# A change to a kernel

A Trainium2 kernel in raw Bass. Each change is traced through the code before it is run; then its result is given, and at the end why.

## The inputs

From the reference program:

~~~python
D_MODEL = 1024
BATCH = 1
SEQ = 256
DEPTH = 1
A_HEADS = 8
A_HEAD_DIM = 128
IDX_HEADS = 8
IDX_DIM = 64
TOPK_MAX = 256
Q_BLOCK = 128
REL_BUCKETS = 32
REL_MAX_DIST = 128
B_HEADS = 8
B_HEAD_DIM = D_MODEL // B_HEADS
B_CHUNK = 64
C_HEADS = 4
C_QK_DIM = 256
C_V_DIM = 512
C_CHUNK = 128
N_GROUPS = 4
EXPERTS_PER_GROUP = 8
N_EXPERTS = N_GROUPS * EXPERTS_PER_GROUP
EXPERT_TOPK = 2
D_EXPERT = 512
EPS = 1e-6
A_WIDTH = A_HEADS * A_HEAD_DIM
B_WIDTH = B_HEADS * B_HEAD_DIM
C_QK_WIDTH = C_HEADS * C_QK_DIM
C_V_WIDTH = C_HEADS * C_V_DIM
IN_SPLITS = (A_WIDTH, A_WIDTH, A_WIDTH, IDX_HEADS * IDX_DIM, IDX_DIM, IDX_HEADS,
             B_WIDTH, B_WIDTH, B_WIDTH, B_WIDTH,
             C_QK_WIDTH, C_QK_WIDTH, C_V_WIDTH, C_V_WIDTH,
             D_MODEL, D_MODEL, D_MODEL)
N_IN = sum(IN_SPLITS)
DEPTH_2 = 2
N_A = DEPTH_2 // 2
N_B = DEPTH_2 - N_A
D_FF = ((8 * D_MODEL // 3 + 127) // 128) * 128
FFN_RES_SCALE = 0.5
D_A = 2 * D_MODEL
CHUNK = 128
SGU_GROUPS = 8
def setup_inputs(seed=0):
    out = dict(first_inputs(seed))
    for name, value in second_inputs(seed + 1).items():
        if name != "x":
            out[name + "_2"] = value
    return out
def setup_inputs(seed=0):
    import zlib
    import numpy as np
    out = dict(_drawn_inputs(seed))
    spreads = {}
    factors = {'norm2_g': 2.765,
     'hgrn_norm_g': 4.145,
     'router_group_b': 64.0,
     'router_expert_b': 8.0,
     'ffn_norm_2': 3.866,
     'mix_norm_2': 3.916,
     'a_ln_g_2': 33.074,
     'a_ln_b_2': 32.238,
     'a_b_s_2': 4.81,
     'kv_norm_2': 20.349,
     'final_norm_2': 8.328}
    for name, (base, spread) in spreads.items():
        noise = np.random.default_rng([zlib.crc32(name.encode()), seed]).standard_normal(out[name].shape)
        drawn = base * np.exp(spread * noise) if base else spread * noise
        out[name] = jnp.asarray(drawn.astype(out[name].dtype))
    for name, factor in factors.items():
        out[name] = (out[name] * factor).astype(out[name].dtype)
    return out
~~~

## The kernel

This version passes the check below. Parts that the changes do not touch are left out, as marked.

~~~python
from contextlib import ExitStack
import numpy as np
import concourse.bass as bass
from concourse import mybir
F32 = mybir.dt.float32
F32R = mybir.dt.float32r
U32 = mybir.dt.uint32
I32 = mybir.dt.int32
ALU = mybir.AluOpType
ACT = mybir.ActivationFunctionType
AX = mybir.AxisListType.X
NR = 5
NH = 4
NQ = 8
EPS = 1e-6
LN_EPS = 1e-5
BIG = 1e30
# ... lines 18 to 22 left out
C_ID, C_ONE, C_J, C_SU, C_SL, C_UI, C_IOTA, C_CM = range(0, 1024, 128)
C_LV = 1024
# ... lines 25 to 28 left out
C_QM, C_RANK = 0, 4
# ... lines 30 to 41 left out
    def wait_ge(self, *key):
        if key not in self.at:
            assert self.dry, key
            return
        s, v = self.at[key]
        if self.past.get(id(s), 0) < v:
            self.past[id(s)] = v
            self.e.wait_ge(s.sem, v)
# ... lines 50 to 67 left out
        self.succ, self.final, self.raw, self.after = None, None, None, None
# ... lines 69 to 75 left out
        self.end, self.name, self.kind = info.get("end", False), info.get("name"), info.get("kind")
        self.width = info.get("width", 512)
        self.after = None
# ... lines 79 to 86 left out
def rv(ap):
    return ap.bitcast(F32R)
def v256(ap):
    return ap.rearrange("p (c n) -> p c n", n=256)
def build(nc, a, out, scr):
    with ExitStack() as ctx:
        base = (nc.sbuf_base + 31) // 32 * 32
        placed = [0]
        def mem(off, n):
            placed[0] += 1
            return nc.alloc_sbuf_tensor_at(f"m{placed[0]}", [128, n], F32, offset=base + 4 * off)[:, :]
        def hl(offh, offl, n):
            return rv(v256(mem(offh, n))), rv(v256(mem(offl, n)))
        bank = [ctx.enter_context(nc.psum_tensor(f"bank{i}", [128, 512], F32)) for i in range(8)]
# ... lines 101 to 110 left out
        slots = {("raw", i): mem(2048 * i, 2048) for i in range(NR)}
# ... lines 112 to 114 left out
        VT = mem(22144, 128)
        V2 = mem(22272, 32)
# ... lines 117 to 130 stand in the diff
        def tiny(n):
            o = top[0]
            top[0] += n
            assert top[0] <= 512
            return small[:, o:o + n]
        plan, G = [], {}
# ... lines 137 to 163 left out
        def plan_gemm2(name, W, kc, cols, evenodd=False):
            G[name] = []
            for g, c in enumerate(cols):
                for k0 in range(0, kc, 8):
                    ld = load(lambda r: r[:, 0:2048].rearrange("p (k n) -> p k n", n=256),
                              W[k0 * 128:(k0 + 8) * 128, c:c + 256].rearrange("(k p) n -> p k n", p=128))
                    for b in range(2):
                        v = ld.raw.rearrange("p (k n) -> p k n", n=256)
                        v = v[:, :, b:256:2] if evenodd else v[:, :, 128 * b:128 * b + 128]
                        G[name].append(Piece(plan, ld, v, 1024, name=name, g=g, b=b, k=k0,
                                             end=k0 + 8 == kc and (kc > 8 or b == 1)))
# ... lines 175 to 183 left out
        def expert_src(e, s):
# ... lines 185 to 191 stand in the diff
                                       for j in range(4)]
# ... lines 193 to 218 left out
        ld = load(lambda r: r[:, 0:576].rearrange("p (k n) -> p k n", n=72),
                  win[:, IK:IK + 72].rearrange("(k p) n -> p k n", p=128))
# ... lines 221 to 248 left out
        ld = load(lambda r: r.rearrange("p (k n) -> p k n", n=256), wkv[:, 0:256].rearrange("(k p) n -> p k n", p=128))
# ... lines 250 to 257 left out
        for p in plan:
            p.before = None
            if p.ada is None:
                p.slot = s % NH
                p.H, p.L = hs[p.slot][:, 0:p.n], ls[p.slot][:, 0:p.n]
# ... lines 263 to 273 stand in the diff
        flag, gw = tiny(1), tiny(8)
        vp, colp, g2p = tiny(24), tiny(16), tiny(8)
        ssq = tiny(4)
        bn, mv = tiny(48), tiny(4)
        ss1, ssr, ssf = tiny(2), tiny(2), [tiny(2) for _ in range(9)]
# ... lines 279 to 299 left out
        mg = mem(33312, 2048)
# ... lines 301 to 304 left out
        obT = hl(24864, 31264, 2048)
# ... lines 306 to 323 stand in the diff
        fin = [rv(mem(28960 + 512 * i, 512)) for i in range(4)]
# ... lines 325 to 360 left out
        rt = {k: tmp2(4) for k in ("g1", "g2", "Gh")}
# ... lines 362 to 403 left out
        where_is = {}
        def tensor(e, w):
            ticks = Ticks()
            holder, turn = {}, {"m": 0, "s": 0}
            def take(which, *key):
                if which in turn:
                    i = 4 * (which == "s") + turn[which] % 4
                    turn[which] += 1
                else:
                    i = which
                if i in holder:
                    w.wait_ge("taken", holder[i])
                holder[i] = key
                where_is[key] = i
                return bank[i]
            def full(ins, *key):
                then_inc(ins, f"full{where_is[key]}", ("full", key))
            def used(ins, p, *keys):
                then_inc(ins, "used", skey(p, "used"),
                         *[("full", k) for k in keys])
            def three(o, s, m, first, last, skip=False):
                e.matmul(o, s[0], m[0], start=first, stop=False, skip_group_check=skip)
                e.matmul(o, s[0], m[1], start=False, stop=False, skip_group_check=skip)
                return e.matmul(o, s[1], m[0], start=False, stop=last, skip_group_check=skip)
            def walk(name):
                for p in G[name]:
                    yield p
                    if p.end:
                        ticks.ended.add(p.name)
                    ticks.tick()
            def parts(p, o, n):
                return rv(p.H)[:, o:o + n], rv(p.L)[:, o:o + n]
# ... lines 436 to 466 left out
            def turn_pair(key, src, c, D=None):
                b = take("s", *key)
                for i in range(4):
                    v = src[:, i % 2, (c + i // 2) * 128:(c + i // 2 + 1) * 128]
                    o = b[:, 128 * i:128 * i + 128]
                    if D is None:
                        ins = e.transpose(o, v, K(C_ID))
                    else:
                        w.wait_ge(("f2" if key[0] == "kv" else key[0]) + "D", i % 2)
                        ins = e.matmul(o, v, D[:, 128 * (i % 2):128 * (i % 2) + 128], start=True, stop=True)
                full(ins, *key)
# ... lines 478 to 593 left out
            def retention():
                for h in range(4):
# ... lines 596 to 609 left out
                    w.wait_ge("taken", ("cd", h))
                    for i in range(2):
# ... lines 612 to 617 left out
                        full(ins, "co", h, i)
# ... lines 619 to 624 stand in the diff
            def slow_turn(name, src, key, chunks):
                w.wait_ge(*key)
                for c in range(0, chunks, 2):
# ... lines 628 to 696 stand in the diff
                                       start=i == 0, stop=i == 1)
# ... lines 698 to 704 left out
# ... lines 705 to 715 stand in the diff
                for i in range(2):
                    c = 2 * (s - 4) + i
                    w.wait_ge("taken", ("et", q))
                    for n in range(2):
                        for j, ld in enumerate(XL["set", q, s]):
                            w.wait_ge("ld", ld.n)
                            ins = e.matmul(b[n][32 * j:32 * j + 32, :], eT[q % 2][:, 128 * c + 32 * j:128 * c + 32 * j + 32],
                                           ld.raw[:, 1024 * i + 512 * n:1024 * i + 512 * n + 512], start=c == 0, stop=c == 3,
                                           skip_group_check=True)
                then_inc(ins, "ex_used", ("exu", q, s), ("full", ("ed", q)))
            def experts():
                for q in range(NQ):
# ... lines 728 to 731 left out
# ... lines 732 to 740 stand in the diff
# ... lines 741 to 747 left out
            def scatter(q):
                for t in range(2):
                    for n in range(2):
                        b = take(4 + n, "ey", q, t, n)
                        w.wait_ge("finL", q, n)
# ... lines 753 to 904 left out
            for p in walk("iw"):
                w.wait_ge(*skey(p, "L"))
# ... lines 907 to 930 left out
            ticks.spawn(slow_turn("ocT", oc.rearrange("p (t n) -> p t n", t=2), ("oc2",), 16))
# ... lines 932 to 938 stand in the diff
            held = dict(holder)
# ... lines 940 to 962 left out
            for p in walk("kk"):
                w.wait_ge(*skey(p, "L"))
# ... lines 965 to 979 left out
        def scalar(e, w):
            ticks = Ticks()
            split = [0]
            def inc(ins, what, *keys):
                then_inc(ins, "act_" + what, *keys)
            def taken(ins, *key, also=()):
                then_inc(ins, f"bank{where_is[key]}_act", ("taken", key), *also)
            def got(*key):
                w.wait_ge("full", key)
                return bank[where_is[key]]
# ... lines 990 to 1000 left out
            def walk(name):
                for p in G[name]:
                    ahead(p)
                    yield p
                    if p.end:
                        ticks.ended.add(p.name)
                    ticks.tick()
# ... lines 1008 to 1046 left out
            def split_high(name, T, src, key):
                w.wait_ge(*key)
                for i in range(2):
                    o = T[0].rearrange("p c n -> p (c n)")[:, 1024 * i:1024 * i + 1024]
                    inc(e.activation(o, src[:, 1024 * i:1024 * i + 1024], ACT.Copy), "split", (name + "H", i))
# ... lines 1052 to 1158 left out
            def branch(name):
                for i in range(4):
                    def ev_gate(p):
# ... lines 1162 to 1166 left out
                        elif name == "C":
# ... lines 1168 to 1185 stand in the diff
                    w.wait_ge("finf", q, n)
                    if q:
                        w.wait_ge("full", ("ey", q - 1, 1, 1))
                    inc(e.activation(fin[2 * n], sg if n else hgx, ACT.Copy), "moe", ("finH", q, n))
# ... lines 1190 to 1199 stand in the diff
                    b = got("et", q)
                    if q > 1:
                        w.wait_ge("exu", q - 2, 5)
                    taken(e.activation(eT[q % 2], b[:, :], ACT.Copy), "et", q)
                    hidden_high(q)
            def overflow():
# ... lines 1206 to 1209 left out
                for ex in range(32):
                    for t in range(2):
                        b = got("og", ex, 0, t)
                        if ex:
                            w.wait_ge("taken", ("og", ex - 1, 1, t))
                        taken(e.activation(osg[t], b[:, :], ACT.Silu), "og", ex, 0, t)
                    for t in range(2):
                        b = got("ot", ex, t)
                        if ex:
                            w.wait_ge("ovu", ex - 1, 5)
# ... lines 1220 to 1363 left out
            ticks.spawn(slow_turn("ocT", ocT, 16))
# ... lines 1365 to 1400 stand in the diff
                w.wait_ge("y", 7, t, 1)
# ... lines 1402 to 1441 left out
        def vector(e, w):
# ... lines 1443 to 1445 left out
            def inc(ins, what, *keys):
                then_inc(ins, "dve_" + what, *keys)
            def taken(ins, *key, also=()):
                then_inc(ins, f"bank{where_is[key]}_dve", ("taken", key), *also)
            def got(*key):
                w.wait_ge("full", key)
                return bank[where_is[key]]
            def then(ins):
                links[0] += 1
                then_inc(ins, "dve_chain", ("chain", links[0]))
                w.wait_ge("chain", links[0])
# ... lines 1457 to 1482 left out
            def walk(name):
                for p in G[name]:
                    ahead(p)
                    yield p
                    if p.end:
                        ticks.ended.add(p.name)
                    ticks.tick()
# ... lines 1490 to 1545 left out
            def split_low(name, T, src):
                for i in range(2):
                    w.wait_ge(name + "H", i)
                    H, L = [z.rearrange("p c n -> p (c n)")[:, 1024 * i:1024 * i + 1024] for z in T]
                    inc(e.tensor_tensor(L, src[:, 1024 * i:1024 * i + 1024], H.bitcast(F32), ALU.subtract), "split",
                        (name + "L", i))
# ... lines 1552 to 1686 left out
                    taken(e.tensor_tensor(A[:, 256:384], b[:, 256:384], dec[:, 0:128], ALU.mult), "cd", h)
# ... lines 1688 to 1697 left out
            def branch(name):
                for i in range(4):
                    def ev_out(p):
# ... lines 1701 to 1706 left out
                        if name == "A":
                            w.wait_ge("ob2")
                            taken(e.tensor_tensor(mg[:, 512 * i:512 * i + 512], s, b[:, :], ALU.mult), *key,
                                  also=[("bs", "A", i), ("mg", "A", i)])
# ... lines 1711 to 1730 stand in the diff
                                            op1=ALU.mult))
                w.wait_ge("colp", 9)
                inc(e.scalar_tensor_tensor(out=g2p, in0=colp[:, 8:16], scalar=1.0, in1=vp[:, 16:24], op0=ALU.add,
                                           op1=ALU.mult), "router", ("g2p",))
                w.wait_ge("router")
                inc(e.tensor_tensor(rWs, rW, cols[:, 16:24].unsqueeze(2).to_broadcast([128, 8, 36]), ALU.mult), "router",
                    ("rWs",))
# ... lines 1738 to 1745 stand in the diff
                s2 = ssq.rearrange("p (t g) -> p t g", g=2)
                inc(e.tensor_reduce(ssr, s2, AX, ALU.add), "route", ("rss",))
# ... lines 1748 to 1750 left out
                w.wait_ge("taken", ("rbias",))
# ... lines 1752 to 1755 left out
                w.wait_ge("taken", ("lg", 1))
# ... lines 1757 to 1771 stand in the diff
                then(ins)
                then(e.tensor_copy(R["m8"][:, :, 0:2], R["E"][:, :, 0:2]))
# ... lines 1774 to 1811 stand in the diff
                                      KX[:, C_QM:C_QM + 4].unsqueeze(1).to_broadcast([128, 8, 4]), ALU.mult), "gw")
                w.wait_ge("taken", ("gw",))
                inc(e.tensor_reduce(gw, R["gm"],
                                    AX, ALU.add), "route", ("gw",))
            def experts():
                w.wait_ge("gt", 11)
# ... lines 1818 to 1823 stand in the diff
                    w.wait_ge("sg", q)
                    w.wait_ge("gw")
                    if q:
                        w.wait_ge("full", ("et", q - 1))
                        w.wait_ge("finL", q - 1, 1)
# ... lines 1829 to 1981 left out
            taken(e.tensor_copy(V2[:, 8:17], b[:, 128:137]), "rows", also=[("vt",)])
# ... lines 1983 to 2049 left out
            ticks.spawn(slow_turn("ocT", ocT, 16))
# ... lines 2051 to 2067 stand in the diff
            when(e, w, overflow)
# ... lines 2069 to 2108 left out
        def gpsimd(e, w):
            ticks = Ticks()
            def inc(ins, what, *keys):
                then_inc(ins, "pool_" + what, *keys)
# ... lines 2113 to 2194 left out
                        inc(e.tensor_tensor(m, m, gs[name][:, o:o + n], ALU.add), "mg", ("mg", name, i, b), ("bs", name, i))
# ... lines 2196 to 2240 left out
            run("cv")
# ... lines 2242 to 2254 stand in the diff
            run("zu")
# ... lines 2256 to 2264 left out
        def sync(e, w):
            split = [0]
            fetched = set()
            def fetch(ld):
                if ld.prev:
                    w.wait_ge(*(ld.prev.release or skey(ld.prev.final, "L")))
                then_inc(e.dma_start(ld.dst(ld.raw), ld.src), f"ld_{ld.slot[0]}{ld.slot[1]}", ("ld", ld.n), by=16)
                fetched.add(ld.n)
            def ahead(p):
                while split[0] < reach(p):
                    q = plan[split[0]]
                    split[0] += 1
                    if q.load.final is q and q.load.succ and q.load.succ.n not in fetched:
                        fetch(q.load.succ)
# ... lines 2279 to 2282 left out
            def first(kind, n):
                return next(ld for ld in loads if ld.slot == (kind, n))
            def branch(name):
                for i in range(4):
# ... lines 2287 to 2289 left out
                    if g in (4, 10) and q:
                        kind = g // 2
                        if kind == 2:
                            w.wait_ge(*skey(G["Aw3"][-1], "used"))
                        else:
                            w.wait_ge("full", ("ocT", 7))
                        then_inc(e.dma_start(gt1 if kind == 2 else gt2, a["ada_b"][0][kind * 1024:(kind + 1) * 1024]
                                             .partition_broadcast(128)), f"gt_in{kind}", ("gt_b", kind), by=16)
                    if name == "C":
# ... lines 2299 to 2304 stand in the diff
                    for s in range(6):
# ... lines 2306 to 2312 left out
            then_inc(e.dma_start(KX, a["consts"][:, C_N:]), "consts_in", ("consts",), by=16)
# ... lines 2314 to 2330 left out
            for g in range(4):
# ... lines 2332 to 2337 stand in the diff
                for s in range(6):
# ... lines 2339 to 2345 left out
            w.wait_ge("exu", 7, 5)
# ... lines 2347 to 2391 left out
    parts = [f(p == j), f(1.0), f(p + j == 127), f(p < j), f(p > j), f(p <= j), f(j), f(np.where(j <= p, 0.0, -BIG))]
# ... lines 2393 to 2395 left out
    lg = np.log(1.0 - 2.0 ** (-5.0 - np.arange(4)))
# ... lines 2397 to 2405 left out
    return np.ascontiguousarray(np.concatenate(parts, axis=1).astype(np.float32))
# ... lines 2407 to 2433 left out
~~~

## The check

Each version is built for the chip and then run in the instruction-level simulator with its race detector on. The run must end, and the outputs must be finite and agree with the reference within bounds. A version can fail by a data race, a semaphore race, a deadlock, NaN or inf, wrong values, a read of memory that it has not written, or a refusal by the build. The simulator fills memory that was never written with NaN and refuses most reads of bytes that still belong to an earlier tile.

## Change 1, to the kernel above

~~~diff
--- before.py
+++ after.py
@@ -117,14 +117,15 @@
         x = mem(22304, 2048).rearrange("p (t n) -> p t n", t=2)
         small = mem(24352, 512)
         KX = mem(53120, 36)
-        ex_slots = [("ex", i) for i in range(13)]
         for i, o in enumerate((31264, 24864, 44576, 48688)):
             slots["ex", i] = mem(o, 2048)
             slots["over", i] = mem(o, 2048)
-        for i in range(5):
-            ex_slots[4 + i] = ("raw", i)
+        slots["ex", 4] = mem(18432 + C_LV, 2048)
         for i in range(4):
-            slots["ex", 9 + i] = mem(10240 + 2048 * i, 2048)
+            slots["ex", 5 + i] = mem(10240 + 2048 * i, 2048)
+        for i in range(3):
+            slots["pre", i] = mem(37408 + 2048 * i, 2048)
+        ex_ring = [("ex", i) for i in range(5)] + [("raw", i) for i in range(5)] + [("ex", i) for i in range(5, 9)]
         def K(c, n=128):
             return KC[:, c:c + n]
         top = [0]
@@ -185,7 +186,8 @@
             W = a[("expert_w_gate", "expert_w_up", "expert_w_down")[s // 2]][0, e]
             return W.rearrange("(p h k) n -> p h (k n)", p=128, h=2)[:, s % 2, :]
         def plan_experts():
-            order = ex_slots * 14 + [("raw", i) for i in range(5)] + [("ex", i) for i in (9, 0, 1, 2, 3)]
+            order = ex_ring[:5] + [("pre", i) for i in range(3)] + ex_ring[5:] + ex_ring * 12
+            order += ex_ring[:5] + [("raw", 3), ("raw", 4)]
             for q in range(NQ):
                 for s in range(6):
                     XL["set", q, s] = [load(lambda r: r, expert_src(4 * q + j, s), order.pop(0), ("exu", q, s))
@@ -263,11 +265,11 @@
                 p.before, had[p.slot] = had[p.slot], p
                 s += 1
         last_wo, first_ffn = G["wo"][-1].j, G["f0g0"][0].j
-        for p in plan[first_ffn:first_ffn + NH]:
-            p.after = ("exu", 7, 4)
+        for i, p in enumerate(plan[first_ffn:first_ffn + NH]):
+            p.after = ("exu", 7, 3 if i < 2 else 4)
         def skey(p, what):
             return (what, p.j)
-        eps, cs, cols, g1, g2 = tiny(2), tiny(8), tiny(32), tiny(8), tiny(8)
+        eps, cs, cols, g1, g2 = tiny(4), tiny(8), tiny(32), tiny(8), tiny(8)
         lbz, lb, omlb = tiny(8), tiny(8), tiny(8)
         m8, mx, sm_ = [tiny(8), tiny(8)], tiny(16), tiny(16)
         ssb, rc = tiny(16), tiny(8)
@@ -306,18 +308,20 @@
         cgs = mem(35872, 512)
         ocT = hl(35360, 39456, 4096)
         mgT = hl(26912, 28960, 2048)
-        rW, rWg, rWs = [mem(33312 + 288 * i, 288).rearrange("p (k n) -> p k n", n=36) for i in range(3)]
-        rB = mem(34176, 36)
-        wos = mem(34592, 512)
-        rj = mem(35104, 512)
-        rF = v256(mem(41504, 2048))
+        rW, rWg, rWs = [mem(o, 288).rearrange("p (k n) -> p k n", n=36) for o in (50736, 21504, 21792)]
+        rB = mem(51024, 36)
+        wos = mem(34336, 512)
+        rj = mem(34848, 512)
+        rF = [v256(mem(o, 1024)) for o in (33312, 46624)]
+        rC = mem(51424, 128)
         xs = [rv(mem(o, 2048).rearrange("p (t n) -> p t n", t=2)) for o in (26912, 28960)]
-        Z = mem(50736, 1024)
+        Z = mem(51064, 360)
         GW = mem(51760, 128).rearrange("p (t n) -> p t n", t=2)
         rk = mem(51888, 64)
         Sx = mem(33312, 2048).rearrange("p (t n) -> p t n", t=2)
         ST = rv(mem(26912, 2048)).rearrange("p (q n) -> p q n", q=NQ)
-        XG = mem(35360, 8192).rearrange("p (k n) -> p k n", k=8)
+        XG = mem(35360, 8192).rearrange("p (q k n) -> p q k n", q=NQ, k=8)
+        parts_of = [(0, 2), (2, 5), (5, 8)]
         sg, hgx = mem(43552, 512), mem(44064, 512)
         eT = [mem(46624, 512), mem(47136, 512)]
         y = [mem(47664, 1024), mem(50736, 1024)]
@@ -619,6 +623,8 @@
                         yield
             def branch(name, XT, ready, kc):
                 for i in range(4):
+                    if name == "C" and i == 2:
+                        router_bias()
                     gemm2(f"{name}g{i}", hT, h_ready)
                     gemm2(f"{name}w{i}", XT, ready, kc)
                     ada(*adas[name][i])
@@ -628,69 +634,108 @@
                     turn_pair((name, c // 2), src, c)
                     yield
                 yield
-            def gather(hh, banks):
-                for k in range(8):
-                    b = take(banks[k % len(banks)], "ga", hh, k)
-                    n = 0
-                    for i in range(2):
-                        w.wait_ge("Sx", hh, i)
-                        for part in range(2):
-                            w.wait_ge("xs", part, i)
-                            ins = e.matmul(b[:, :], xs[part][:, i, k:1024:8], rv(Sx[:, i, 512 * hh:512 * hh + 512]),
-                                           start=n == 0, stop=n == 3)
-                            n += 1
-                    full(ins, "ga", hh, k)
+            def warm(n):
+                for _ in range(n):
+                    e.matmul(bank[where_is["wo", 0, 1]][:, 0:128], K(C_ID), K(C_ONE), start=True, stop=True)
+            def gather(g, banks):
+                q0, q1 = parts_of[g]
+                n = 128 * (q1 - q0)
+                per = 512 // n
+                o = {}
+                for ks in ([(0, 2, 4, 6), (1,), (3,), (5,), (7,)] if per > 1 else [(k,) for k in range(8)]):
+                    for part, i in ((0, 0), (0, 1), (1, 0), (1, 1)):
+                        w.wait_ge("xs", part, i)
+                        w.wait_ge("Sx", g, i)
+                        for k in ks:
+                            if (part, i) == (0, 0) and k % per == 0:
+                                o[k // per] = take(banks[k // per % len(banks)], "ga", g, k // per)
+                            ins = e.matmul(o[k // per][:, k % per * n:k % per * n + n], xs[part][:, i, k:1024:8],
+                                           rv(Sx[:, i, 128 * q0:128 * q1]), start=(part, i) == (0, 0),
+                                           stop=(part, i) == (1, 1))
+                            if (part, i) == (1, 1) and k % per == per - 1:
+                                full(ins, "ga", g, k // per)
             def router_bias():
                 w.wait_ge("rWs")
                 b = take("s", "rbias")
                 for c in range(8):
                     ins = e.matmul(b[:, 0:36], K(C_ONE), rWs[:, c, :], start=c == 0, stop=c == 7)
                 full(ins, "rbias")
-            def x_turn(g):
-                for t in range(2):
+            def x_turn(g, ts=(0, 1)):
+                for t in ts:
                     w.wait_ge("x1", t, g)
-                for cp in (2 * g, 2 * g + 1):
-                    turn_pair(("r", cp), x, 2 * cp)
-            def router(g, b):
-                for t in range(2):
-                    for c in range(4 * g, 4 * g + 4):
-                        w.wait_ge("rF", c // 2)
-                        w.wait_ge("rWg")
-                        ins = e.matmul(b[t][:, 0:36], rF[:, c, 128 * t:128 * t + 128], rWg[:, c, :], start=c == 0, stop=c == 7)
+                    b = take("s", "r", g, t)
+                    for c in range(4):
+                        o = 512 * g + 128 * c
+                        ins = e.transpose(b[:, 128 * c:128 * c + 128], x[:, t, o:o + 128], K(C_ID))
+                    full(ins, "r", g, t)
+            def router(g, b, ts=(0, 1)):
+                for t in ts:
+                    w.wait_ge("taken", ("r", g, t))
+                    w.wait_ge("rWg")
+                    for c in range(4):
+                        ins = e.matmul(b[t][:, 0:36], rF[g][:, c, 128 * t:128 * t + 128], rWg[:, 4 * g + c, :],
+                                       start=g == 0 and c == 0, stop=g == 1 and c == 3)
                     if g:
                         full(ins, "lg", t)
             def w_out():
                 o, lg = {}, {}
-                for p in walk("wo"):
-                    if p.g and p.k == 4:
-                        x_turn(0)
-                    if p.g and p.k == 6:
-                        lg = [take("s", "lg", t) for t in range(2)]
-                        router(0, lg)
-                    w.wait_ge(*skey(p, "L"))
+                def step(p, t):
                     for i in range(p.m):
                         k = p.k + i
-                        w.wait_ge("mgL", k // 4)
+                        w.wait_ge("mgL", k // 2)
+                        if k == 0:
+                            o[t] = take("m", "wo", p.g, t)
+                        rows = slice(128 * t, 128 * t + 128)
+                        ins = three(o[t][:, :], (mgT[0][:, k, rows], mgT[1][:, k, rows]), parts(p, 512 * i, 512),
+                                    k == 0, k == 7)
+                    return ins
+                held = []
+                for p in walk("wo"):
+                    w.wait_ge(*skey(p, "L"))
+                    if p.k < 4:
                         for t in range(2):
-                            if k == 0:
-                                o[t] = take("m", "wo", p.g, t)
-                            rows = slice(128 * t, 128 * t + 128)
-                            ins = three(o[t][:, :], (mgT[0][:, k, rows], mgT[1][:, k, rows]), parts(p, 512 * i, 512),
-                                        k == 0, k == 7)
-                    used(ins, p, *([("wo", p.g, t) for t in range(2)] if p.end else []))
-                x_turn(1)
-                router(1, lg)
+                            ins = step(p, t)
+                        used(ins, p)
+                        continue
+                    held.append(p)
+                    if p.k < 6:
+                        if p.g:
+                            x_turn(0)
+                            lg = [take("s", "lg", t) for t in range(2)]
+                        continue
+                    for t in range(2):
+                        for h in held:
+                            ins = step(h, t)
+                            if t:
+                                used(ins, h, *([("wo", p.g, 1)] if h is p else []))
+                        if t == 0:
+                            full(ins, "wo", p.g, 0)
+                    held.clear()
+                    if p.g == 0:
+                        continue
+                    router(0, lg)
+                    x_turn(1, (0,))
+                    warm(4)
+                    router(1, lg, (0,))
+                    warm(2)
+                    x_turn(1, (1,))
+                    warm(4)
+                    router(1, lg, (1,))
+                    warm(10)
             def route():
                 w.wait_ge("SEL")
-                b = take("s", "rank")
-                e.matmul(b[:, 0:32], K(C_SU), GW[:, 0, 0:32], start=True, stop=True)
-                e.matmul(b[:, 32:64], K(C_SU), GW[:, 1, 0:32], start=True, stop=False)
-                e.matmul(b[:, 32:64], K(C_ONE), GW[:, 0, 0:32], start=False, stop=True)
-                e.matmul(b[:, 64:96], K(C_ONE), GW[:, 0, 0:32], start=True, stop=False)
-                full(e.matmul(b[:, 64:96], K(C_ONE), GW[:, 1, 0:32], start=False, stop=True), "rank")
-                gather(0, (0, 1, 2, 3))
+                b = take(3, "rank")
+                e.matmul(b[:, 0:32], rC, GW[:, 0, 0:32], start=True, stop=True)
+                e.matmul(b[:, 32:64], rC, GW[:, 1, 0:32], start=True, stop=False)
+                full(e.matmul(b[:, 32:64], K(C_ONE), GW[:, 0, 0:32], start=False, stop=True), "rank")
+                b = take(2, "sum")
+                e.matmul(b[:, 0:32], K(C_ONE), GW[:, 0, 0:32], start=True, stop=False)
+                full(e.matmul(b[:, 0:32], K(C_ONE), GW[:, 1, 0:32], start=False, stop=True), "sum")
+                warm(3)
+                gather(0, (4, 5, 6, 7))
+            def slot_gates():
                 w.wait_ge("GT")
-                b = take(4, "gw")
+                b = take(1, "gw")
                 for q in range(NQ):
                     for i in range(2):
                         ins = e.matmul(b[:, 4 * q:4 * q + 4], Sx[:, i, 128 * q:128 * q + 128], GW[:, i, 32 + 4 * q:36 + 4 * q],
@@ -705,11 +750,10 @@
             def up(q, s, b):
                 for i in range(4):
                     k = 4 * (s % 2) + i
-                    w.wait_ge("XG", q // 4, k)
+                    w.wait_ge("XG", (q + 1) // 3, k)
                     for j, ld in enumerate(XL["set", q, s]):
                         w.wait_ge("ld", ld.n)
-                        c = 128 * q + 32 * j
-                        ins = e.matmul(b[32 * j:32 * j + 32, :], XG[:, k, c:c + 32], ld.raw[:, 512 * i:512 * i + 512],
+                        ins = e.matmul(b[32 * j:32 * j + 32, :], XG[:, q, k, 32 * j:32 * j + 32], ld.raw[:, 512 * i:512 * i + 512],
                                        start=k == 0, stop=k == 7, skip_group_check=True)
                 then_inc(ins, "ex_used", ("exu", q, s), ("full", ("eu", q, s // 2)))
             def down(q, s, b):
@@ -732,9 +776,12 @@
                     up(q, 1, b)
                     b = take(2 + q % 2, "eu", q, 1)
                     up(q, 2, b)
+                    if q == 0:
+                        slot_gates()
                     up(q, 3, b)
                     if q == 0:
                         gather(1, (4, 5, 6, 7))
+                        gather(2, (4, 5, 6, 7))
                         slots_turned()
                     w.wait_ge("hg", q)
                     b = take(5, "et", q)
@@ -932,7 +979,6 @@
             branch("B", obT, lambda k: ("obT", k // 2), 8)
             ticks.join()
             branch("C", ocT, lambda k: ("ocT", k // 2), 16)
-            router_bias()
             w_out()
             route()
             experts()
@@ -1168,18 +1214,36 @@
                             w.wait_ge("full", ("ada", 5))
                         taken(e.activation(gs[name], b[:, :], ACT.Sigmoid), p.name, p.g, also=[("bg_s", name, i)])
                     run(f"{name}g{i}", ev_gate)
+                    if name == "C" and i == 3:
+                        e.activation(eps[:, 2:3], eps[:, 0:1], ACT.Sqrt)
+                        for j in range(3):
+                            mg_high(j)
                     run(f"{name}w{i}")
                     run(("ada", *adas[name][i]))
+            def mg_high(j):
+                w.wait_ge(*skey(G["Cg3"][-1], "used"))
+                w.wait_ge("mg", "C", j, 1)
+                o = slice(512 * j, 512 * j + 512)
+                inc(e.activation(mgT[0].rearrange("p c n -> p (c n)")[:, o], mg[:, o], ACT.Copy), "split", ("mgH", j))
             def x_high():
                 w.wait_ge(*skey(G["wo"][-1], "used"))
                 for i in range(2):
                     w.wait_ge("rrec")
                     inc(e.activation(xs[0][:, i, :], x[:, i, :], ACT.Copy, scale=ssr[:, i:i + 1]), "xs", ("xs", 0, i))
-            def gather(hh):
-                for k in range(1, 8, 2):
-                    b = got("ga", hh, k)
-                    taken(e.activation(XG[:, k, 512 * hh:512 * hh + 512], b[:, :], ACT.Identity, scale=g2p[:, k:k + 1],
-                                       bias=colp[:, k:k + 1]), "ga", hh, k, also=[("XG", hh, k)])
+            def gather(g):
+                q0, q1 = parts_of[g]
+                n = 128 * (q1 - q0)
+                per = 512 // n
+                for k in range(8):
+                    if k // per % 2 == 0:
+                        continue
+                    b = got("ga", g, k // per)
+                    z = b[:, k % per * n:k % per * n + n].rearrange("p (q n) -> p q n", n=128)
+                    ins = e.activation(XG[:, q0:q1, k, :], z, ACT.Identity, scale=g2p[:, k:k + 1], bias=colp[:, k:k + 1])
+                    if k % per == per - 1:
+                        taken(ins, "ga", g, k // per, also=[("XG", g, k)])
+                    else:
+                        inc(ins, "xg", ("XG", g, k))
             def hidden_high(q):
                 for n in range(2):
                     w.wait_ge("full", ("ed", q))
@@ -1190,10 +1254,12 @@
             def experts():
                 for q in range(NQ):
                     b = got("eu", q, 0)
-                    w.wait_ge(*(("finL", q - 1, 1) if q else ("gw",)))
+                    if q:
+                        w.wait_ge("finL", q - 1, 1)
                     taken(e.activation(sg, b[:, :], ACT.Silu), "eu", q, 0, also=[("sg", q)])
                     if q == 0:
                         gather(1)
+                        gather(2)
                         for s in range(NQ):
                             b = got("ST", s)
                             taken(e.activation(ST[:, s, :], b[:, 0:256], ACT.Copy), "ST", s)
@@ -1365,36 +1431,35 @@
             branch("B")
             ticks.join()
             branch("C")
-            split_high("mg", mgT, mg, ("mg", "C", 3, 1))
-            def x_copy(cp):
-                b = got("r", cp)
-                taken(e.activation(rF[:, 2 * cp:2 * cp + 2, :].rearrange("p c n -> p (c n)"), b[:, :], ACT.Copy), "r", cp,
-                      also=[("rF", cp)])
-            def x_squares(g):
-                for t in range(2):
-                    w.wait_ge("x1", t, g)
-                    if g or t:
-                        w.wait_ge("rsq", 2 * g + t - 1)
-                    c = 2 * t + g
-                    inc(e.activation(rj, x[:, t, 512 * g:512 * g + 512], ACT.Square, accum_out=ssq[:, c:c + 1]), "sq",
-                        ("rsq", 2 * g + t))
+            mg_high(3)
+            def x_copy(g, t):
+                b = got("r", g, t)
+                taken(e.activation(rF[g][:, :, 128 * t:128 * t + 128], b[:, :].rearrange("p (c n) -> p c n", n=128), ACT.Copy),
+                      "r", g, t)
+            def x_square(g, t):
+                w.wait_ge("x1", t, g)
+                if g or t:
+                    w.wait_ge("rsq", 2 * g + t - 1)
+                c = 2 * t + g
+                inc(e.activation(rj, x[:, t, 512 * g:512 * g + 512], ACT.Square, accum_out=ssq[:, c:c + 1]), "sq",
+                    ("rsq", 2 * g + t))
             for p in walk("wo"):
                 if p.g and p.k == 4:
-                    x_squares(0)
-                if p.g and p.k == 6:
-                    x_copy(0)
-                    x_copy(1)
-            x_squares(1)
-            x_copy(2)
-            x_copy(3)
+                    x_square(0, 0)
+                    x_square(0, 1)
+                    x_copy(0, 0)
+                    x_copy(0, 1)
+            for t in range(2):
+                x_square(1, t)
+                x_copy(1, t)
             w.wait_ge("rss")
             root(ssr, 1024, eps[:, 0:1], ("rroot",))
+            x_high()
+            gather(0)
             w.wait_ge("gexp0")
             inc(e.activation(rt["g2"], rt["g1"], ACT.Exp), "route", ("gexp",))
             w.wait_ge("d0")
             inc(e.activation(rt["E"], rt["d"], ACT.Exp), "route", ("E",))
-            x_high()
-            gather(0)
             experts()
             when(e, w, overflow)
             for t in range(2):
@@ -1711,20 +1776,49 @@
                         else:
                             c = o if name == "C" else 0
                             taken(e.tensor_tensor(s, s, b[:, 0:n], ALU.mult), *key, also=[("bsv", name, i, int(c > 0))])
+                    if name == "C" and i == 1:
+                        router_weights()
                     run(f"{name}g{i}")
+                    if name == "C" and i == 3:
+                        for j in range(3):
+                            mg_low(j)
                     run(f"{name}w{i}", ev_out)
                     run_ada(*adas[name][i])
-            def x_low():
-                for i in range(2):
-                    w.wait_ge("xs", 0, i)
-                    inc(e.scalar_tensor_tensor(out=xs[1][:, i, :], in0=x[:, i, :], scalar=ssr[:, i:i + 1],
-                                               in1=xs[0][:, i, :].bitcast(F32), op0=ALU.mult, op1=ALU.subtract), "xs",
-                        ("xs", 1, i))
-            def gather(hh):
-                for k in range(0, 8, 2):
-                    b = got("ga", hh, k)
-                    taken(e.tensor_scalar(XG[:, k, 512 * hh:512 * hh + 512], b[:, :], g2p[:, k:k + 1], colp[:, k:k + 1],
-                                          ALU.mult, ALU.add), "ga", hh, k, also=[("XG", hh, k)])
+                    if name == "C" and i == 2:
+                        b = got("rbias")
+                        taken(e.tensor_tensor(rt["bias"], b[:, 0:36], rB, ALU.add), "rbias")
+            def mg_low(j):
+                w.wait_ge("mgH", j)
+                o = slice(512 * j, 512 * j + 512)
+                H, L = [z.rearrange("p c n -> p (c n)")[:, o] for z in mgT]
+                inc(e.tensor_tensor(L, mg[:, o], H.bitcast(F32), ALU.subtract), "split", ("mgL", j))
+            def x_low(i):
+                w.wait_ge("xs", 0, i)
+                inc(e.scalar_tensor_tensor(out=xs[1][:, i, :], in0=x[:, i, :], scalar=ssr[:, i:i + 1],
+                                           in1=xs[0][:, i, :].bitcast(F32), op0=ALU.mult, op1=ALU.subtract), "xs", ("xs", 1, i))
+            def slots_of(g):
+                q0, q1 = parts_of[g]
+                n = 4 * (q1 - q0)
+                b = bank[where_is["rank",]]
+                for t in range(2):
+                    o = rv(Sx[:, t, 128 * q0:128 * q1]).rearrange("p (e r) -> p e r", r=32)
+                    v = b[:, 32 * t + 4 * q0:32 * t + 4 * q1].unsqueeze(2).to_broadcast([128, n, 32])
+                    inc(e.tensor_tensor(o, KX[:, C_RANK:C_RANK + 32].unsqueeze(1).to_broadcast([128, n, 32]), v, ALU.is_equal),
+                        "route", ("Sx", g, t))
+            def gather(g):
+                q0, q1 = parts_of[g]
+                n = 128 * (q1 - q0)
+                per = 512 // n
+                for k in range(8):
+                    if k // per % 2:
+                        continue
+                    b = got("ga", g, k // per)
+                    z = b[:, k % per * n:k % per * n + n].rearrange("p (q n) -> p q n", n=128)
+                    ins = e.tensor_scalar(XG[:, q0:q1, k, :], z, g2p[:, k:k + 1], colp[:, k:k + 1], ALU.mult, ALU.add)
+                    if k % per == per - 1:
+                        taken(ins, "ga", g, k // per, also=[("XG", g, k)])
+                    else:
+                        inc(ins, "xg", ("XG", g, k))
             def router_weights():
                 w.wait_ge("cols", 9)
                 then(e.scalar_tensor_tensor(out=g2, in0=cols[:, 24:32], scalar=1.0, in1=VT[:, 56:64], op0=ALU.add,
@@ -1738,8 +1832,8 @@
                 inc(e.tensor_tensor(rWg, rW, g2.unsqueeze(2).to_broadcast([128, 8, 36]), ALU.mult), "router", ("rWg",))
                 then(e.tensor_scalar(rt["i8"], K(C_IOTA, 8), -128.0, None, ALU.add))
                 then(e.tensor_scalar(rt["m8"], K(C_IOTA, 16).rearrange("p (t n) -> p t n", t=2), 0.0, BIG, ALU.mult, ALU.add))
-                b = got("rbias")
-                taken(e.tensor_tensor(rt["bias"], b[:, 0:36], rB, ALU.add), "rbias")
+                inc(e.scalar_tensor_tensor(out=rC, in0=K(C_ID), scalar=-1000.0, in1=K(C_SU), op0=ALU.mult, op1=ALU.add),
+                    "router", ("rC",))
             def route():
                 R = rt
                 w.wait_ge("rsq", 3)
@@ -1757,15 +1851,21 @@
                 gl, el, Gh = R["Lg"][:, :, 0:4], R["Lg"][:, :, 4:36], R["Gh"]
                 def bc(z, n):
                     return z.unsqueeze(2).to_broadcast([128, 2, n])
-                io = R["i8"][:, 0:4].unsqueeze(1).to_broadcast([128, 2, 4])
+                io = R["i8"][:, 0:4]
                 then(e.tensor_reduce(R["m"], gl, AX, ALU.max))
-                then(e.tensor_tensor(R["g1"], gl, bc(R["m"], 4), ALU.is_equal))
-                then(e.tensor_tensor(R["g1"], R["g1"], io, ALU.mult))
+                for t in range(2):
+                    ins = e.scalar_tensor_tensor(out=R["g1"][:, t, :], in0=gl[:, t, :], scalar=R["m"][:, t:t + 1], in1=io,
+                                                 op0=ALU.is_equal, op1=ALU.mult)
+                then(ins)
                 then(e.tensor_reduce(R["m2"], R["g1"], AX, ALU.min))
-                then(e.tensor_tensor(Gh, io, bc(R["m2"], 4), ALU.is_equal))
-                inc(e.tensor_tensor(R["g1"], gl, bc(R["m"], 4), ALU.subtract), "route", ("gexp0",))
-                then(e.tensor_tensor(R["pr"], el.rearrange("p t (g e) -> p t g e", g=4),
-                                     Gh.unsqueeze(3).to_broadcast([128, 2, 4, 8]), ALU.mult))
+                for t in range(2):
+                    ins = e.scalar_tensor_tensor(out=R["pr"][:, t], in0=io.unsqueeze(2).to_broadcast([128, 4, 8]),
+                                                 scalar=R["m2"][:, t:t + 1], in1=el[:, t, :].rearrange("p (g e) -> p g e", g=4),
+                                                 op0=ALU.is_equal, op1=ALU.mult)
+                inc(ins, "route", ("pr",))
+                inc(e.tensor_tensor(Gh, io.unsqueeze(1).to_broadcast([128, 2, 4]), bc(R["m2"], 4), ALU.is_equal), "route",
+                    ("Gh",))
+                w.wait_ge("pr")
                 then(e.tensor_reduce(R["ing"], R["pr"].rearrange("p t g e -> p t e g"), AX, ALU.add))
                 for t in range(2):
                     ins = e.max(R["E"][:, t, :], R["ing"][:, t, :])
@@ -1774,38 +1874,42 @@
                 for t in range(2):
                     ins = e.match_replace(R["rep"][:, t, :], R["m8"][:, t, :], R["ing"][:, t, :], GONE)
                 then(ins)
-                then(e.tensor_scalar(R["sel"], R["rep"], -2e38, None, ALU.is_le))
                 SEL, GT = [GW[:, :, o:o + 32].rearrange("p t (g e) -> p t g e", g=4) for o in (0, 32)]
                 hot = Gh.unsqueeze(3).to_broadcast([128, 2, 4, 8])
-                inc(e.tensor_tensor(SEL, hot, R["sel"].unsqueeze(2).to_broadcast([128, 2, 4, 8]), ALU.mult), "route", ("SEL",))
+                w.wait_ge("Gh")
+                for t in range(2):
+                    ins = e.scalar_tensor_tensor(out=SEL[:, t], in0=R["rep"][:, t, :].unsqueeze(1).to_broadcast([128, 4, 8]),
+                                                 scalar=-2e38, in1=Gh[:, t, :].unsqueeze(2).to_broadcast([128, 4, 8]),
+                                                 op0=ALU.is_le, op1=ALU.mult)
+                inc(ins, "route", ("SEL",))
+                inc(e.tensor_tensor(R["g1"], gl, bc(R["m"], 4), ALU.subtract), "route", ("gexp0",))
                 inc(e.tensor_tensor(R["d"], R["ing"], bc(R["m8"][:, :, 0:1].rearrange("p t n -> p (t n)"), 8), ALU.subtract),
                     "route", ("d0",))
-                x_low()
-                b = got("rank")
-                w.wait_ge("SEL")
-                then(e.scalar_tensor_tensor(out=rk, in0=GW[:, :, 0:32], scalar=-1000.0,
-                                            in1=b[:, 0:64].rearrange("p (t n) -> p t n", t=2), op0=ALU.mult, op1=ALU.add))
-                for hh in range(2):
-                    for t in range(2):
-                        o = rv(Sx[:, t, 512 * hh:512 * hh + 512]).rearrange("p (e r) -> p e r", r=32)
-                        v = rk[:, 32 * t + 16 * hh:32 * t + 16 * hh + 16].unsqueeze(2).to_broadcast([128, 16, 32])
-                        inc(e.tensor_tensor(o, KX[:, C_RANK:C_RANK + 32].unsqueeze(1).to_broadcast([128, 16, 32]), v,
-                                            ALU.is_equal), "route", ("Sx", hh, t))
+                x_low(0)
+                got("rank")
+                slots_of(0)
+                x_low(1)
+                slots_of(1)
+                inc(e.tensor_scalar(R["sel"], R["rep"], -2e38, None, ALU.is_le), "route", ("sel",))
+                gather(0)
+                slots_of(2)
+                taken(e.tensor_copy(rk, bank[where_is["rank",]][:, 0:64]), "rank", also=[("rk",)])
+                b = got("sum")
+                inc(e.tensor_reduce(R["cm"], b[:, 0:32], AX, ALU.max), "route", ("cm",))
+                w.wait_ge("cm")
+                taken(e.tensor_scalar(R["fl"], R["cm"], 32.5, None, ALU.is_gt), "sum")
+                w.wait_ge("taken", ("sum",))
+                inc(e.tensor_copy(flag.bitcast(I32), R["fl"]), "route", ("gi",))
                 w.wait_ge("gexp")
                 then(e.tensor_reduce(R["gs"], R["g2"], AX, ALU.add))
                 w.wait_ge("E")
+                w.wait_ge("sel")
                 then(e.tensor_tensor(R["E"], R["E"], R["sel"], ALU.mult))
                 then(e.tensor_reduce(R["den"], R["E"], AX, ALU.add))
                 then(e.tensor_tensor(R["den"], R["den"], R["gs"], ALU.mult))
                 then(e.reciprocal(R["den"], R["den"]))
                 then(e.tensor_tensor(R["wg"], R["E"], bc(R["den"], 8), ALU.mult))
                 inc(e.tensor_tensor(GT, hot, R["wg"].unsqueeze(2).to_broadcast([128, 2, 4, 8]), ALU.mult), "route", ("GT",))
-                gather(0)
-                b = bank[where_is["rank",]]
-                then(e.tensor_reduce(R["cm"], b[:, 64:96], AX, ALU.max))
-                taken(e.tensor_scalar(R["fl"], R["cm"], 32.5, None, ALU.is_gt), "rank")
-                w.wait_ge("taken", ("rank",))
-                inc(e.tensor_copy(flag.bitcast(I32), R["fl"]), "route", ("gi",))
                 b = got("gw")
                 taken(e.tensor_tensor(R["gm"],
                                       b[:, 0:32].rearrange("p (q j) -> p q j", j=4),
@@ -1818,6 +1922,7 @@
                 for q in range(NQ):
                     if q == 0:
                         gather(1)
+                        gather(2)
                     else:
                         add_y(q - 1)
                     b = got("eu", q, 1)
@@ -2051,17 +2156,16 @@
             branch("B")
             ticks.join()
             branch("C")
-            split_low("mg", mgT, mg)
+            mg_low(3)
             def ev_wo(p):
                 for t in range(2):
                     b = got("wo", p.g, t)
                     w.wait_ge("gt", 5)
-                    w.wait_ge(*(("x1", 1 - t, p.g - (t == 0)) if p.g or t else ("mgL", 1)))
+                    w.wait_ge(*(("x1", 1 - t, p.g - (t == 0)) if p.g or t else ("mgL", 3)))
                     taken(e.tensor_tensor(wos, b[:, :], gt1[:, 512 * p.g:512 * p.g + 512], ALU.mult), "wo", p.g, t)
                     w.wait_ge("taken", ("wo", p.g, t))
                     o = x[:, t, 512 * p.g:512 * p.g + 512]
                     inc(e.tensor_tensor(o, o, wos, ALU.add), "x", ("x1", t, p.g))
-            router_weights()
             run("wo", ev_wo)
             route()
             experts()
@@ -2242,13 +2346,13 @@
             run("bg", ev_bg)
             ticks.join()
             branch("B")
-            branch("C")
-            w.wait_ge("mgL", 1)
+            w.wait_ge("full", ("ocT", 7))
             for dst, src in ((rW[:, :, 0:4], a["router_group_w"][0].rearrange("(k p) n -> p k n", p=128)),
                              (rW[:, :, 4:36], a["router_expert_w"][0].rearrange("(k p) n -> p k n", p=128)),
                              (rB[:, 0:4], a["router_group_b"][0].partition_broadcast(128)),
                              (rB[:, 4:36], a["router_expert_b"][0].partition_broadcast(128))):
                 then_inc(e.dma_start(dst, src), "router_in", ("router",), by=16)
+            branch("C")
             when(e, w, lambda: w.wait_ge("ov_y"))
             run("zv")
             ticks.spawn(sgu_norm())
@@ -2299,6 +2403,9 @@
                         w.wait_ge("full", ("ocT", 7))
                         w.wait_ge(*skey(G["Bw3"][-1], "used"))
                         fetch(first("ex", i))
+                        if i == 0:
+                            w.wait_ge("taken", ("cd", 3))
+                            fetch(first("ex", 4))
             def overflow():
                 w.wait_ge("y", 7, 1, 1)
                 for ex in range(32):
@@ -2332,6 +2439,10 @@
                 run(f"cg{g}", ("ada", *later[4 + g]))
             branch("B")
             branch("C")
+            ahead(G["wo"][0])
+            w.wait_ge(*skey(G["Cw3"][-1], "used"))
+            for i in range(3):
+                fetch(first("pre", i))
             run("wo")
             w.wait_ge(*skey(G["wo"][-1], "used"))
             for q in range(NQ):
~~~

### Trace

1. Hunks in order.
- Slots: `ex 4` is new at `18432 + C_LV`, `ex 5..8` take 10240–18432, three `pre` slots lie at 37408–43552, and there is a new `ex_ring`.
- `plan_experts`: new order of loads.
- `p.after` becomes 3 or 4; `eps` grows to 4.
- Buffers `rW`, `rWg`, `rWs`, `rB`, `wos`, `rj`, `rF`, `Z` move; `rC` is new; `XG` becomes q-major.
- Tensor: `router_bias` earlier, `warm`, three gathers, `x_turn` and `router` per t, `w_out` holds pieces, `rank` in bank 3, `sum` in bank 2, `gw` in bank 1.
- Scalar: `mg_high` per quarter, `gather(g)`, the `gw` wait dropped, x copies per t.
- Vector: `mg_low`, `router_weights` in C1, rewritten `route`.
- Gpsimd: router DMAs before branch C. Sync: early fetch of `ex 4` and `pre`.

2. Is the load order the right length? The need is 8·6·4 = 192. The list gives 5+3+9+14·12 = 185, plus 5+2 = 192. Set (0,0) gets `ex 0..3`; set (0,1) gets `ex 4`, `pre 0..2`. No pop from an empty list.

3. `pre` shares bytes with `XG`. q takes 1024 floats: q0–q1 are 35360–37408, and `pre 0` begins at 37408. `gather(0)` writes only q0–q1. `gather(1)` and `gather(2)` write q2–q7, after PE issued `up(0, 1)` and `up(0, 3)`; the writers wait on `("ga", 1, k)`, set by later matmuls. The Trainium skill states that matmuls start and complete in program order, so the `pre` readers are finished. The DMA into `pre` follows `skey(G["Cw3"][-1], "used")`, the last `ocT` reader. Closed.

4. Does `p.after` match the last use of 10240–18432? The last `ex 5..8` sit at positions 181–184; minus 168 these are 13–16, so sets 3, 3, 3, 4. With hs first and ls second, pieces in slots 0 and 1 touch `ex 5` and `ex 7` (set 3), slots 2 and 3 touch `ex 6` and `ex 8` (set 4). `3 if i < 2 else 4` fits when the first FFN piece has slot 0; the slot array lines are left out.

5. Bytes moved into `mg` (33312–35360): `rF[0]` is quarters 0–1, `wos` quarter 2, `rj` quarter 3. First writer: `wos`, after `("mgL", 3)` on vector, whose `mg_low` follows `mgH`. `rF[0]` and `rj` come after `x1`, hence later. `Sx` overwrites all of it after `got("rank")`, which follows the router matmuls, and after `("rsq", 3)`. `rF[1]` at 46624–47648 ends before `y[0]` at 47664, and `eT` comes later.

6. `Z` shrinks to 360, ending at 51424 where `rC` starts; `rC` ends at 51552, below `GW` at 51760. The visible temporaries add up to about 358 (Lg 72, pr 64, seven of 16, gm 32, bias 36, the rest small). The allocator lines are left out, but the sum fits. `y[1]` overlaps these only at q = 1, after `gw`.

7. Early `router_weights`: can `("cols", 9)` be late and block vector at C1? `gt 11` and `g in (4, 10)` show that branch adas include g 4 and 10; `later[4 + g]` runs four units before branches B and C, which matches groups 8 and 9 in two halves. So cols 9 appears complete before branches B and C, though the list is left out. Router DMAs wait on `("full", ("ocT", 7))`, after branch B, with no need of C; PE takes `rWs` only at C2. `rbias` is evicted by vector after C2. No cycle shows.

8. `mg_high(j)` for j < 3 stands between Cg3 and Cw3. It waits on Cg3's last `used`, whose pieces scalar and vector have already split, and `("mg", "C", j, 1)`, from Cw0–Cw2. Quarter j holds chunks 2j and 2j+1, matching `mgL, k // 2`. Closed.

9. `w_out`, pieces k = 0, 2, 4, 6. At k = 4 the piece is held; in group 1 PE does `x_turn(0)`, then takes `lg`. At k = 6 t = 0 runs over both held pieces, then `full`; t = 1 raises `used` for k = 4, then k = 6, the plan order. Two held of four slots leaves splitting room. Scalar blocks at k = 4 on `("r", 0, t)`, which PE emits without needing piece 6. The s banks: r, r, lg, lg, then r(1,0) reuses r(0,0), already taken. Closed.

10. `warm` writes the bank of `("wo", 0, 1)` without `take`. At its first call PE has waited for `x1` of t = 1, g = 0, so vector has read that bank. In `route` it comes after `rank` (bank 3) and `sum` (bank 2): could it be bank 3? That hangs on the "m" count modulo 4, in lines left out. With wo starting at bank 0 it is bank 1, which suits `gw` taking bank 1 later. Not shown otherwise.

11. `rank`: `rC` = SU − 1000·ID, so `rC.T @ SEL` gives the count minus 1000 where selected, as the old `rk` did. The second `start=True` in bank 3 clears bits, not data; per the skill the finished columns 0:32 survive, and 32:64 then accumulate. `slots_of` reads one PSUM input, as VectorE allows.

12. `gather(0)`: n = 256, per = 2. Even k complete in four banks before odd k starts in columns 256:512, so no open group is cleared. `full` comes at odd k. Vector drains banks 4 and 6, scalar 5 and 7; the first half raises `xg`, the second `taken`. For g = 1, 2 one bank per k; k = 4 waits on k = 0. XG index `(q + 1) // 3` gives 0,0,1,1,1,2,2,2, the parts.

13. Order among engines: vector issues `gexp0`, `d0`, both `x_low` and `Sx` before `gather(0)`; scalar does `x_high`, `gather(0)`, then Exp; vector waits for `gexp` only afterwards. `up(0, 2)` takes bank 2 after `sum` is taken, with `GT` following; `slot_gates` then runs and vector gets `gw`. No cycle. The dropped scalar `gw` wait guards nothing read by `sg`; vector still waits `gw`.

14. Rewritten routing: `is_equal` then `mult` reproduces `g1`, `pr` and `SEL`; `sel`, `Gh` and `pr` all have waits before reading. `g1` is overwritten after `m2` was chained.

15. `ex 4` over the constants waits on `("taken", ("cd", 3))` and ocT; constants below 1024 stay. `rWg` at 21504 starts where `ex 4` ends.

16. Weighing: no printed line yields a fault. The riskiest new accesses are `pre` under `XG`, closed by the PE order before `("ga", 1, k)`, and `warm`, closed by the `x1` wait apart from the bank number. The forecast is a pass, with the rest of the risk in unprinted bank counts and buffer places.

Verdict before the run: it passes the check (chance of passing: 77 in 100).

### Result

The version passed the check. It also gave the right result on a Trainium2 chip.

## Why change 1 passed

A near version failed with a data race:

~~~text
PsumBankConflict: PSUM bank conflict (core 0): Activation READ(bank4) and the earlier DVE READ(bank4) both use PSUM bank 4, partitions 0-31, and nothing orders them: the earlier instruction is DVE instruction #600 and engine Activation is only synchronized with DVE instructions through #596.
[cut]
~~~

From that version to this one:

~~~diff
--- before.py
+++ after.py
@@ -643,6 +643,5 @@
                 per = 512 // n
                 o = {}
-                for k0 in range(0, 8, 8 if g == 0 else 1):
-                    ks = range(k0, k0 + (8 if g == 0 else 1))
+                for ks in ([(0, 2, 4, 6), (1,), (3,), (5,), (7,)] if per > 1 else [(k,) for k in range(8)]):
                     for part, i in ((0, 0), (0, 1), (1, 0), (1, 1)):
                         w.wait_ge("xs", part, i)
@@ -653,5 +652,5 @@
                             ins = e.matmul(o[k // per][:, k % per * n:k % per * n + n], xs[part][:, i, k:1024:8],
                                            rv(Sx[:, i, 128 * q0:128 * q1]), start=(part, i) == (0, 0),
-                                           stop=(part, i) == (1, 1), skip_group_check=True)
+                                           stop=(part, i) == (1, 1))
                             if (part, i) == (1, 1) and k % per == per - 1:
                                 full(ins, "ga", g, k // per)
@@ -1236,9 +1235,14 @@
                 n = 128 * (q1 - q0)
                 per = 512 // n
-                for k in range(1, 8, 2):
+                for k in range(8):
+                    if k // per % 2 == 0:
+                        continue
                     b = got("ga", g, k // per)
                     z = b[:, k % per * n:k % per * n + n].rearrange("p (q n) -> p q n", n=128)
-                    taken(e.activation(XG[:, q0:q1, k, :], z, ACT.Identity, scale=g2p[:, k:k + 1], bias=colp[:, k:k + 1]),
-                          "ga", g, k // per, also=[("XG", g, k)])
+                    ins = e.activation(XG[:, q0:q1, k, :], z, ACT.Identity, scale=g2p[:, k:k + 1], bias=colp[:, k:k + 1])
+                    if k % per == per - 1:
+                        taken(ins, "ga", g, k // per, also=[("XG", g, k)])
+                    else:
+                        inc(ins, "xg", ("XG", g, k))
             def hidden_high(q):
                 for n in range(2):
@@ -1806,12 +1810,14 @@
                 n = 128 * (q1 - q0)
                 per = 512 // n
-                for k in range(0, 8, 2):
+                for k in range(8):
+                    if k // per % 2:
+                        continue
                     b = got("ga", g, k // per)
                     z = b[:, k % per * n:k % per * n + n].rearrange("p (q n) -> p q n", n=128)
                     ins = e.tensor_scalar(XG[:, q0:q1, k, :], z, g2p[:, k:k + 1], colp[:, k:k + 1], ALU.mult, ALU.add)
-                    if per > 1:
+                    if k % per == per - 1:
+                        taken(ins, "ga", g, k // per, also=[("XG", g, k)])
+                    else:
                         inc(ins, "xg", ("XG", g, k))
-                    else:
-                        taken(ins, "ga", g, k, also=[("XG", g, k)])
             def router_weights():
                 w.wait_ge("cols", 9)
~~~

The tightest place is the first gather. With `parts_of[0]` = (0, 2), `n` is 256 and `per` is 2, so one PSUM bank holds two values of `k`: banks 4, 5, 6, 7 hold k = 0/1, 2/3, 4/5, 6/7. The evictions are split by `k // per % 2`: Vector drains banks 4 and 6, Scalar banks 5 and 7, so no bank is read by both engines. The odd `k` carries `taken`, after the even one on the same engine.

The near version split by parity of `k`: Scalar looped over `range(1, 8, 2)` and Vector over `range(0, 8, 2)`. For k = 0 and k = 1 both engines then read bank 4 after the same `full`, with no wait between them. The message names exactly that: an Activation read and a DVE read of bank 4, unordered. The message prints no `k`, but in the first gather bank 4 holds only k = 0 and 1, and in the later ones, with `per` = 1, only Vector reads it.

The rule is in the Trainium skill's PSUM page: two engines on one bank and quadrant collide, two reads included, even at disjoint columns. The new `ks` list serves another rule: the even group of a bank ends before the odd group's `start` clears that quadrant's bits. The near version's message does not test that.

The trace in hindsight. The forecast was right. Step 12 decided it: "Vector drains banks 4 and 6, scalar 5 and 7", with even `k` complete before odd `k` starts; recounted, both hold. It did not name the read-against-read conflict which that split prevents, and step 16 called `pre` and `warm` the riskiest accesses instead. Step 13's "Scalar does `x_high`, `gather(0)`, then Exp" matches the diff. Step 13 is false in one part: vector issues `slots_of(2)`, the last part of `Sx`, after `gather(0)`, and only parts 0 and 1 come before it. Step 14 names `is_equal` for `SEL` too, where the code has `op0=ALU.is_le`. Neither slip changes the verdict. Steps 4, 7, 8 and 10 rested partly on left-out lines: first FFN slot, ada groups, `mg` chunks, "m" count. The pass settles those doubts for the simulator's checks, and the chip run gave the right result.

To carry over. When a change packs two output blocks into the same quadrants of one PSUM bank, check that the eviction work is divided between engines by bank and not by block index, or that a wait orders the two engines, since two engines reading one bank and quadrant unordered conflict even in disjoint columns; check too that one accumulation group there ends before the `start` of the next one.
